# A change to a kernel

A Trainium2 kernel in raw Bass for eight cores. Each change is traced through the code before it is run; then its result is given, and at the end why.

## The inputs

From the reference program:

~~~python
D_MODEL = 1024
BATCH = 8
SEQ = 2048
DEPTH = 4
DEC_BATCH = 8
DEC_SEQ = 64
PAST_LEN = 1024
CHUNK = 64
D_MIX = D_MODEL
D_POOL = D_MIX // 2
D_CONV = D_MIX - D_POOL
POOL_WINDOWS = (2, 4, 8, 16)
N_POOL_GROUPS = len(POOL_WINDOWS)
POOL_GROUP = D_POOL // N_POOL_GROUPS
POOL_STATE = max(POOL_WINDOWS) - 1
N_CONV_HEADS = 8
CONV_HEAD = D_CONV // N_CONV_HEADS
CONV_WIDTH = 3
D_FF = ((8 * D_MODEL // 3 + 127) // 128) * 128
D_IN = D_POOL + 3 * D_CONV
EPS = 1e-6
kernel_name = "hybrid_pool_shortconv_streaming_encoder_step"
def setup_inputs(seed: int = 0) -> dict:
    key = jax.random.key(seed)
    ks = jax.random.split(key, 24)
    f32 = jnp.float32
    def nrm(k, shape, scale):
        return jax.random.normal(k, shape, f32) * scale
    def gain(k, shape):
        return 1.0 + 0.02 * jax.random.normal(k, shape, f32)
    return {
        "x_prompt": nrm(ks[0], (BATCH, SEQ, D_MODEL), 1.0),
        "x_sample": nrm(ks[1], (DEC_BATCH, DEC_SEQ, D_MODEL), 1.0),
        "state_pool": nrm(ks[2], (DEPTH, DEC_BATCH, POOL_STATE, D_POOL), 1.0),
        "state_conv": nrm(ks[3], (DEPTH, DEC_BATCH, CONV_WIDTH - 1, D_CONV), 1.0),
        "state_ffn_conv": nrm(ks[4], (DEPTH, DEC_BATCH, CONV_WIDTH - 1, 2 * D_FF), 1.0),
        "w_in": nrm(ks[5], (DEPTH, D_MODEL, D_IN), D_MODEL ** -0.5),
        "pool_mix": nrm(ks[6], (DEPTH, N_POOL_GROUPS, POOL_GROUP, POOL_GROUP), POOL_GROUP ** -0.5),
        "pool_scale": gain(ks[7], (DEPTH, D_POOL)),
        "conv_w": nrm(ks[8], (DEPTH, CONV_WIDTH, D_CONV), CONV_WIDTH ** -0.5),
        "g_pool_out": gain(ks[9], (DEPTH, D_POOL)),
        "g_conv_out": gain(ks[10], (DEPTH, D_CONV)),
        "w_out": nrm(ks[11], (DEPTH, D_MIX, D_MODEL), D_MIX ** -0.5),
        "g_pre_mix": gain(ks[12], (DEPTH, D_MODEL)),
        "g_post_mix": gain(ks[13], (DEPTH, D_MODEL)),
        "g_pre_ffn": gain(ks[14], (DEPTH, D_MODEL)),
        "g_post_ffn": gain(ks[15], (DEPTH, D_MODEL)),
        "w_up": nrm(ks[16], (DEPTH, D_MODEL, 2 * D_FF), D_MODEL ** -0.5),
        "ffn_conv_w": nrm(ks[17], (DEPTH, CONV_WIDTH, 2 * D_FF), CONV_WIDTH ** -0.5),
        "w_down": nrm(ks[18], (DEPTH, D_FF, D_MODEL), D_FF ** -0.5),
        "g_final": gain(ks[19], (D_MODEL,)),
    }
~~~

## The kernel

This version passes the check below. Parts that the changes do not touch are left out, as marked.

~~~python
import numpy as np
from contextlib import ExitStack
import concourse.bass as bass
import concourse.mybir as mybir
from concourse.bass_utils import run_bass_kernel_spmd
F32 = mybir.dt.float32
BF16 = mybir.dt.bfloat16
ALU = mybir.AluOpType
AF = mybir.ActivationFunctionType
NCORES = 8
L = 4
D = 1024
KT = 8
DFF = 2816
NPAIR = 22
# ... lines 16 to 21 left out
V_PSCALE, V_GPOOL, V_GCONV, V_CW, V_FW = 0, 4, 8, 12, 24
NV_L = 156
NV = L * NV_L
G_PREM, G_POSTM, G_PREF, G_POSTF, G_FIN = 0, 1, 2, 3, 4 * L
# ... lines 26 to 31 left out
    def up(self, key):
        self.n += self.step
        self.at[key] = self.n
        return self.step
class Engine:
# ... lines 37 to 40 left out
    def wait_ge(self, sem, key):
        if self.counting:
            return
        v = sem.at[key]
        if self.seen.get(id(sem), 0) < v:
            self.seen[id(sem)] = v
            self.i.wait_ge(sem.h, v)
# ... lines 48 to 52 left out
class V:
    def __init__(self, t, off, n, dt=F32):
        self.n = n
        w = n if dt == F32 else n // 2
        self.t = t[:, off:off + w] if dt == F32 else t[:, off:off + w].bitcast(BF16)
    def ap(self, lo, hi, p=128):
        assert 0 <= lo < hi <= self.n, (lo, hi, self.n)
        return self.t[0:p, lo:hi]
# ... lines 61 to 102 left out
NSLOT = 12
NXS = 8
NT = 17
# ... lines 106 to 108 left out
NB = 1104
GAP = 1024
ZTILES = ((0, 352), (352, 336), (688, 336), (HB, 368), (HB + 368, 368), (HB + 736, 368))
NPART = 24
FIRST = 6
# ... lines 114 to 121 left out
def parts_of(l):
    if l:
        return [(ci, j) for ci in range(6) for j in ZORDER]
    return [(ci, j) for j in ZORDER for ci in (0, 1)] + [(ci, j) for ci in range(2, 6) for j in ZORDER]
PARTS = [parts_of(l) for l in range(L)]
# ... lines 127 to 150 stand in the diff
DB_TILES = (16,) + tuple(range(8, 16))
DB_PAIRS = (1, 2, 3, 1, 2, 0, 1, 2, 3)
UP_PAIRS = (1, 3, 0, 2)
def norm_order():
    us = [("i", 0, t) for t in range(FIRST)]
    for l in range(L):
        for p in range(NPART):
            us += late_squares(l, p)
        us += [(l, "o", t) for t in range(NT)]
        us += [(l, "d", t) for t in DA_TILES + DB_TILES[:-1]]
    return us + [(L - 1, "d", DB_TILES[-1])]
NORMS = norm_order()
NORM_AT = {u: i for i, u in enumerate(NORMS)}
POSTS = [(l, k, t) for l in range(L) for k in "od" for t in (range(NT) if k == "o" else DA_TILES + DB_TILES)]
POST_AT = {u: i for i, u in enumerate(POSTS)}
USES = NORMS
USE_AT = NORM_AT
def is_final(u):
    return u[:2] == (L - 1, "d")
# ... lines 170 to 189 left out
READ, W_SLOT = slots_of_units()
# ... lines 191 to 193 left out
def build_nc():
# ... lines 195 to 198 left out
    stp_d = nc.dram_tensor("stp", [128, L * 4 * 15], F32, kind="ExternalInput").ap()
    stc_d = nc.dram_tensor("stc", [128, L * 4 * 2], F32, kind="ExternalInput").ap()
    stf_d = nc.dram_tensor("stf", [128, L * 44 * 4], F32, kind="ExternalInput").ap()
    vec_d = nc.dram_tensor("vecs", [128, NV], F32, kind="ExternalInput").ap()
# ... lines 203 to 214 left out
    with es:
        def sbuf(name, n32):
            return es.enter_context(nc.sbuf_tensor("sb_" + name, [128, n32], F32))
        def sem(name, step=1):
            return Sem(es.enter_context(nc.semaphore(name)), step)
# ... lines 220 to 222 left out
        b_g = sbuf("g", 2 * D)
        b_pm = sbuf("pm", 256)
        b_vec = sbuf("vec", NV)
        b_stp = sbuf("stp", L * 4 * 15)
        b_stc = sbuf("stc", L * 4 * 2)
        b_cv = sbuf("cv", L * 4 * 15)
        b_cc = sbuf("cc", L * 4 * 2)
        b_uo = sbuf("uo", L * 44 * 4)
        b_cst = sbuf("cst", 128 + 1 + 64 + 3)
        b_id = sbuf("id", 64)
        b_ss = sbuf("ss", 32)
        b_tp = sbuf("tp", 2 * D)
        b_hs = sbuf("hs", 2 * 512)
        R_N = 4 * NB + NPAIR * NB // 2
        b_r = sbuf("r", R_N)
        ps = es.enter_context(nc.psum_tensor("psum_all", [128, 8 * PBANK], F32))
        Z_MM = sem("z_product")
        PM_MM = sem("pool_mix_product")
        ST_MM = sem("head_mean_squares")
        O_MM = sem("token_tile_product")
        U_MM = sem("up_product")
        T_MM = sem("tile_turned_in_psum")
        D_UNIT = sem("down_unit_read")
        A_Z = sem("z_copied")
        A_TAP = sem("conv_newest_tap")
        A_SQ = sem("head_squares")
# ... lines 249 to 256 stand in the diff
        D_INIT = sem("constants_set")
        D_VEC = sem("gains_folded")
        D_CU = sem("gated_u")
        D_PO = sem("pooled")
        D_TAP = sem("conv_tap")
# ... lines 262 to 265 left out
        D_HST = sem("pre_normed")
# ... lines 267 to 277 left out
        P_KC = sem("conv_rows_kept")
        P_EPS = sem("token_mean_eps")
        P_RT = sem("token_root_g")
        P_GATE = sem("gated")
        W_IN = [sem("weights_in_%d" % k, 16) for k in range(NSLOT)]
# ... lines 283 to 294 stand in the diff
        sems += W_IN + X_IN + X_OUT + H_IN + S_IN + S_OUT + list(G_IN.values())
        xv = [V(b_x, i * D, D) for i in range(NXS)]
        hv = [V(b_h, kt * HW // 2, HW, BF16) for kt in range(KT)]
        h3 = b_h[:, :].bitcast(BF16).rearrange("p (k c) -> p k c", k=KT)
        wslot = [V(b_w, s * UNIT // 2, UNIT, BF16) for s in range(NSLOT)]
        gain = {"post": V(b_g, 0, D), "pre": V(b_g, D, D)}
        vec = V(b_vec, 0, NV)
        pmix = V(b_pm, 0, 512, BF16)
        ones128 = V(b_cst, 0, 128, BF16)
        onesblk = V(b_cst, 64, 128, BF16)
        ident = V(b_id, 0, 128, BF16)
        epsv = V(b_cst, 128, 1)
        halfv = V(b_cst, 193, 1)
        invc = [V(b_cst, 129 + 16 * g, 16) for g in range(4)]
        tmp = [V(b_tp, i * D, D) for i in range(2)]
        tmpj = [V(b_tp, i * D, D, BF16) for i in range(2)]
        hst = [V(b_hs, i * 512, D, BF16) for i in range(2)]
        o = 0
        def take(n, cnt, dt=F32):
            nonlocal o
            w = n if dt == F32 else n // 2
            vs = [V(b_r, o + i * w, n, dt) for i in range(cnt)]
# ... lines 317 to 325 left out
        pooled = take(368, 2, BF16)
        sqc = take(368, 2, BF16)
        sqp = take(368, 2, BF16)
        rts = take(736, 2)
        cat_b_off = R_N - KT * NB // 2
# ... lines 331 to 336 stand in the diff
        act_b = take(NB, NPAIR, BF16)
        assert o <= R_N
        def cat(k, a, n):
            a = cat_col(a)
            return cat_a[k].ap(a, a + n) if a < 1024 else cat_b[k].ap(a - 1024, a - 1024 + n)
        def vcol(l, off):
            c = l * NV_L + off
            return vec.ap(c, c + 1)
        def bank(k, lo, hi, p=128):
            return ps[0:p, k * PBANK + lo:k * PBANK + hi]
        def pair(k, p=128):
            return ps[0:p, k * 2 * PBANK:(k + 1) * 2 * PBANK]
        def ss(u, c, p):
            k = NORM_AT[u] % 8 * 2 + c if c < 2 else 16 + POST_AT[u] % 8 * 2 + c - 2
            return b_ss[0:p, k:k + 1]
        def rows(u):
# ... lines 353 to 362 stand in the diff
            return (D_HT, u) if by_pe(u) else (H_IN[NORM_AT[u] % 2], u)
        def hst_free(u):
            i = NORM_AT[u] - 2
# ... lines 366 to 376 stand in the diff
                up_banks[i, t_] = [(6 + 3 * (2 * i + t_) + b) % 8 for b in range(3)]
        def up_pieces(i, t_):
            ks = up_banks[i, t_]
            out = []
# ... lines 381 to 390 left out
        def up_b(i, t_, sh):
            f = up_slot(1, i, t_)
            out = []
            for c, nbk in up_pieces(i, t_):
                base = up_banks[i, t_][c] * PBANK
                d = b_r[:, f + 368 * c:f + 368 * (c + nbk)]
# ... lines 397 to 402 left out
        def run_pe(pe):
# ... lines 404 to 413 left out
            def turn(u, k):
# ... lines 415 to 418 left out
                pe.wait_ge(D_HST, u)
# ... lines 420 to 423 left out
                m.then_inc(T_MM.h, T_MM.up(u))
            def z_product(l, p, m):
# ... lines 426 to 429 left out
                pe.wait_ge(W_IN[W_SLOT[q]], q)
# ... lines 431 to 436 left out
                mm.then_inc(Z_MM.h, Z_MM.up((l, p, m)))
                if ci == 5 and m % 2:
                    release[q] = (Z_MM, (l, p, m))
            def pool_mix(l, p):
# ... lines 441 to 446 left out
                pe.i.matmul(bank(k, 0, n), pmix.ap(j * 128, j * 128 + 128), pooled[p % 2].ap(0, n),
                            start=True, stop=True).then_inc(PM_MM.h, PM_MM.up((l, p)))
            def mean_squares(l, p):
# ... lines 450 to 452 left out
                pe.wait_ge(A_SQ, (l, p, 0))
                pe.i.matmul(bank(0, 0, n), onesblk.ap(0, 128), sqc[p % 2].ap(0, n), start=True, stop=True)
                pe.wait_ge(A_SQ, (l, p, 1))
                pe.i.matmul(bank(1, 0, n), ones128.ap(0, 128), sqp[p % 2].ap(0, n),
                            start=True, stop=True).then_inc(ST_MM.h, ST_MM.up((l, p)))
            def out_product(u, k):
# ... lines 459 to 467 left out
                for kt in range(KT):
                    q = unit_no(l, "o", kt // 2)
                    pe.wait_ge(W_IN[W_SLOT[q]], q)
# ... lines 471 to 475 left out
                m.then_inc(O_MM.h, O_MM.up(u))
# ... lines 477 to 479 left out
            def down_product(u, k, give_back):
# ... lines 481 to 486 left out
                for ui in range(NPAIR // 2):
                    q = unit_no(l, "d" + blk, ui)
                    pe.wait_ge(W_IN[W_SLOT[q]], q)
# ... lines 490 to 496 left out
                    if give_back and ui < NPAIR // 2 - 1:
                        m.then_inc(D_UNIT.h, D_UNIT.up(q))
                        release[q] = (D_UNIT, q)
                m.then_inc(O_MM.h, O_MM.up(u))
                if give_back:
                    release[q] = (O_MM, u)
            def up_product_a(l, i, t_):
# ... lines 504 to 506 left out
                pe.wait_ge(W_IN[W_SLOT[q]], q)
# ... lines 508 to 514 left out
                m.then_inc(U_MM.h, U_MM.up((l, "a", i, t_)))
                if t_:
                    release[q] = (U_MM, (l, "a", i, 1))
            def up_product_b(l, i, t_):
                q = unit_no(l, "ub", i)
                w = wslot[W_SLOT[q]]
                pe.wait_ge(W_IN[W_SLOT[q]], q)
# ... lines 522 to 530 left out
                m.then_inc(U_MM.h, U_MM.up((l, "b", i, t_)))
# ... lines 532 to 535 left out
            for l in range(L):
                for p in range(NPART):
# ... lines 538 to 552 left out
                    for u in out_tile(l, p):
                        out_product(u, 3)
                mean_squares(l, NPART - 2)
                pool_mix(l, NPART - 1)
                turn_of = 0
                for i in range(NPAIR):
                    for t_ in range(2):
# ... lines 560 to 562 left out
                        if i == 0 and t_ == 0:
                            mean_squares(l, NPART - 1)
                    for u in up_tiles({k: (t,) for k, t in UP_STEPS.items()}, l, i):
                        out_product(u, UP_PAIRS[turn_of % 4])
                        turn_of += 1
                for t in DA_TILES:
                    down_product((l, "d", t), UP_PAIRS[turn_of % 4], t == DA_TILES[-1])
                    turn_of += 1
                for i in range(NPAIR):
                    up_product_b(l, i, 0)
                    up_product_b(l, i, 1)
                for t, k in zip(DB_TILES, DB_PAIRS):
# ... lines 575 to 590 stand in the diff
                if POST_AT[u] >= 2:
                    act.wait_ge(D_ADD, POSTS[POST_AT[u] - 2])
                act.i.activation(out=tmpj[POST_AT[u] % 2].ap(0, D, p), in_=pair(pairs_of[u], p), func=AF.Square,
                                 scale=1.0 / 32, accum_out=ss(u, 2, p)).then_inc(A_SSQ.h, A_SSQ.up((u, "post")))
            def squares_pre(u):
                p = rows(u)
                x = slot_of(u)
                if u[0] == "i":
# ... lines 599 to 610 stand in the diff
                act.wait_ge(P_HV, (l, p))
                if p >= 2:
                    act.wait_ge(D_PO, (l, p - 2))
                act.i.activation(out=vb[p % 2].ap(16, 16 + n), in_=bank(0, 0, n),
                                 func=AF.Copy).then_inc(A_Z.h, A_Z.up((l, p, 0)))
                act.wait_ge(Z_MM, (l, p, 1))
                if p >= 2:
                    act.wait_ge(D_CU, (l, p - 2))
                act.i.activation(out=gcs[p % 2].ap(0, n), in_=bank(1, 0, n),
                                 func=AF.Copy).then_inc(A_Z.h, A_Z.up((l, p, 1)))
            def conv_squares(l, p):
                n = ZTILES[PARTS[l][p][0]][1]
                if p >= 2:
                    act.wait_ge(ST_MM, (l, p - 2))
                act.wait_ge(D_MB, (l, p))
                act.i.activation(out=sqc[p % 2].ap(0, n), in_=ca[p % 3].ap(0, n),
                                 func=AF.Square).then_inc(A_SQ.h, A_SQ.up((l, p, 0)))
            def pool_squares(l, p):
                ci, j = PARTS[l][p]
                n = ZTILES[ci][1]
                act.wait_ge(PM_MM, (l, p))
                act.i.activation(out=sqp[p % 2].ap(0, n), in_=bank(4 + p % 2, 0, n), func=AF.Square,
                                 scale=vcol(l, V_PSCALE + j)).then_inc(A_SQ.h, A_SQ.up((l, p, 1)))
            def newest_tap(l, p):
# ... lines 635 to 639 left out
                act.i.activation(out=ca[p % 3].ap(0, n), in_=cub[p % 2].ap(2, 2 + n), func=AF.Copy,
                                 scale=vcol(l, V_CW + 8 + j)).then_inc(A_TAP.h, A_TAP.up((l, p)))
            def head_logs(l, p):
                n = ZTILES[PARTS[l][p][0]][1]
                act.wait_ge(ST_MM, (l, p))
                if p >= 2:
                    act.wait_ge(D_FIN, (l, p - 2, 0))
                src = ps[:, 0:2 * PBANK].rearrange("p (b c) -> p b c", c=PBANK)[:, :, 0:n]
                act.i.activation(out=rts[p % 2].ap(0, 2 * n).rearrange("p (b c) -> p b c", c=n), in_=src, func=AF.Ln,
                                 bias=epsv.ap(0, 1)).then_inc(A_LN.h, A_LN.up((l, p)))
            def head_roots(l, p):
                r = rts[p % 2].ap(0, 2 * ZTILES[PARTS[l][p][0]][1])
                act.wait_ge(A_LN, (l, p))
                act.i.activation(out=r, in_=r, func=AF.Exp, scale=-0.5).then_inc(A_RT.h, A_RT.up((l, p)))
            def up_taps_a(l, i, t_):
                f = up_slot(0, i, t_)
                act.wait_ge(U_MM, (l, "a", i, t_))
                if i >= 2:
                    act.wait_ge(P_GATE, (l, "a", i - 2))
                act.i.activation(out=b_r[:, f:f + 1024], in_=pair(ua_pair[l, i, t_]), func=AF.Copy,
                                 scale=vcol(l, V_FW + 88 + i + NPAIR * t_)).then_inc(A_UT.h, A_UT.up((l, "a", i, t_)))
            def up_taps_b(l, i, t_):
                jt = i + NPAIR * t_
                act.wait_ge(U_MM, (l, "b", i, t_))
# ... lines 664 to 667 left out
                act.wait_ge(S_IN[2], 0)
# ... lines 669 to 673 left out
                for d, src in up_b(i, t_, 0):
                    m = act.i.activation(out=d, in_=src, func=AF.Copy, scale=vcol(l, V_FW + 88 + jt))
                m.then_inc(A_UT.h, A_UT.up((l, "b", i, t_)))
            def silu(l, blk, i):
# ... lines 678 to 680 left out
                g = b_r[:, f:f + n]
                act.i.activation(out=g, in_=g, func=AF.Silu).then_inc(A_SILU.h, A_SILU.up((l, blk, i)))
            for t in range(FIRST):
                squares_pre(("i", 0, t))
            act.wait_ge(VEC_IN, 0)
            act.wait_ge(D_INIT, 0)
            for l in range(L):
                act.wait_ge(VEC_IN, min(l, 1))
                for p in range(NPART):
                    if p:
                        for u in out_tile(l, p - 1):
                            squares_post(u)
                    z_copies(l, p)
                    if p >= 2:
                        head_logs(l, p - 2)
                    newest_tap(l, p)
                    if p >= 2:
                        head_roots(l, p - 2)
                    if p:
                        conv_squares(l, p - 1)
# ... lines 701 to 723 stand in the diff
                squares_post((l, "d", DA_TILES[-1]))
                for i in range(NPAIR):
                    up_taps_b(l, i, 0)
                    if i == 0:
                        squares_pre((l, "d", DA_TILES[-1]))
                    up_taps_b(l, i, 1)
                    silu(l, "b", i)
                for t in DB_TILES[:-1]:
                    squares_post((l, "d", t))
                    squares_pre((l, "d", t))
                squares_post((l, "d", DB_TILES[-1]))
            squares_pre((L - 1, "d", DB_TILES[-1]))
        def run_dve(dve):
# ... lines 737 to 758 stand in the diff
                dve.i.tensor_tensor(x, x, tv, ALU.add).then_inc(D_ADD.h, D_ADD.up(u))
            def turned_copy(u, k):
                a, p = tile_col(u[2])
                dve.wait_ge(T_MM, u)
                src = pair(k).rearrange("p (k c) -> p k c", k=KT)[:, :, 0:p]
                dve.i.tensor_copy(h3[:, :, a:a + p], src).then_inc(D_HT.h, D_HT.up(u))
            def older_taps(l, p):
# ... lines 766 to 768 left out
                dve.wait_ge(A_TAP, (l, p))
                dve.wait_ge(P_HC, (l, p))
                dve.i.scalar_tensor_tensor(c, cu.ap(1, 1 + n), vcol(l, V_CW + 4 + j), c, ALU.mult,
                                           ALU.add).then_inc(D_TAP.h, D_TAP.up((l, p, 1)))
                dve.wait_ge(D_TAP, (l, p, 1))
                dve.i.scalar_tensor_tensor(c, cu.ap(0, n), vcol(l, V_CW + j), c, ALU.mult,
                                           ALU.add).then_inc(D_TAP.h, D_TAP.up((l, p, 0)))
            def pooling(l, p):
                ci, j = PARTS[l][p]
                n = ZTILES[ci][1]
                dve.wait_ge(P_SUM, (l, p))
                if p >= 2:
                    dve.wait_ge(PM_MM, (l, p - 2))
                dve.i.scalar_tensor_tensor(pooled[p % 2].ap(0, n), Tfin[p % 2].ap(0, n), 1.0 / (2 << j),
                                           vb[p % 2].ap(16, 16 + n), ALU.mult,
                                           ALU.subtract).then_inc(D_PO.h, D_PO.up((l, p)))
            def conv_gate(l, p):
                n = ZTILES[PARTS[l][p][0]][1]
                c = ca[p % 3].ap(0, n)
                dve.wait_ge(Z_MM, (l, p, 3))
                dve.wait_ge(D_TAP, (l, p, 0))
                dve.i.tensor_tensor(c, bank(3, 0, n), c, ALU.mult).then_inc(D_MB.h, D_MB.up((l, p)))
            def head_norm(l, p, pool):
                ci, j = PARTS[l][p]
                a, n = ZTILES[ci]
                dve.wait_ge(A_RT, (l, p))
                if pool:
                    dst, src, g = cat(j, a, n), bank(4 + p % 2, 0, n), V_GPOOL
                else:
                    dst, src, g = cat(4 + j, a, n), ca[p % 3].ap(0, n), V_GCONV
                dve.i.scalar_tensor_tensor(dst, src, vcol(l, g + j), rts[p % 2].ap(pool * n, pool * n + n),
                                           ALU.mult, ALU.mult).then_inc(D_FIN.h, D_FIN.up((l, p, pool)))
            def gated_u(l, p):
# ... lines 802 to 804 left out
                dve.wait_ge(Z_MM, (l, p, 2))
                dve.wait_ge(A_Z, (l, p, 1))
                if p >= 2:
                    dve.wait_ge(P_KC, (l, p - 2))
                    dve.wait_ge(A_TAP, (l, p - 2))
# ... lines 810 to 816 left out
                dve.wait_ge(S_IN[1], 0)
                dve.wait_ge(D_TAP, (l, p, 2))
                dve.i.tensor_copy(cu.ap(q, q + 2), b_stc[:, o2:o2 + 2]).then_inc(D_CU.h, D_CU.up((l, p)))
            def up_older_taps_a(l, i, t_):
                f = up_slot(0, i, t_)
                jt = i + NPAIR * t_
                base = ua_pair[l, i, t_] * 2 * PBANK
                dve.wait_ge(A_UT, (l, "a", i, t_))
                d = b_r[:, f + 1:f + 1024]
                dve.i.scalar_tensor_tensor(d, ps[:, base:base + 1023], vcol(l, V_FW + 44 + jt), d, ALU.mult,
                                           ALU.add).then_inc(D_UTAP.h, D_UTAP.up((l, "a", i, t_, 0)))
                dve.wait_ge(D_UTAP, (l, "a", i, t_, 0))
                d = b_r[:, f + 2:f + 1024]
                dve.i.scalar_tensor_tensor(d, ps[:, base:base + 1022], vcol(l, V_FW + jt), d, ALU.mult,
                                           ALU.add).then_inc(D_UTAP.h, D_UTAP.up((l, "a", i, t_, 1)))
# ... lines 832 to 841 left out
            dve.i.memset(ident.ap(0, 128), 1.0).then_inc(D_INIT.h, D_INIT.up("id"))
            dve.i.memset(ones128.ap(0, 128), 1.0 / 128)
            dve.i.memset(onesblk.ap(0, 128), 0.0).then_inc(D_INIT.h, D_INIT.up("blk"))
            dve.wait_ge(D_INIT, "blk")
            dve.i.memset(onesblk.ap(0, 64, 64), 1.0 / 64)
            dve.i.memset(onesblk.t[64:128, 64:128], 1.0 / 64)
            for g in range(4):
                w = 2 << g
                dve.i.memset(invc[g].ap(0, 16), 1.0).then_inc(D_INIT.h, D_INIT.up(("inv", g)))
                dve.wait_ge(D_INIT, ("inv", g))
# ... lines 852 to 855 left out
            dve.i.memset(epsv.ap(0, 1), EPS).then_inc(D_INIT.h, D_INIT.up(0))
# ... lines 857 to 862 left out
            pre_norm(("i", 0, 3))
            pre_norm(("i", 0, 4))
            turned_copy(("i", 0, 3), 2)
            pre_norm(("i", 0, 5))
# ... lines 867 to 893 stand in the diff
                            turned_copy(u, 3)
# ... lines 895 to 924 stand in the diff
                        pre_norm((l, "d", DA_TILES[-1]))
# ... lines 926 to 933 stand in the diff
            def weights(n):
                for _ in range(n):
                    q = issued[0]
                    if q == L * NU:
                        return
                    issued[0] += 1
                    if q >= NSLOT and not pool.counting:
                        pool.wait_ge(*release[READ[q - NSLOT]])
                    k = W_SLOT[q]
                    pool.i.dma_start(out=wslot[k].ap(0, UNIT),
                                     in_=wts_d[unit_source(q)]).then_inc(W_IN[k].h, W_IN[k].up(q))
            def pool_mix_in(l):
                if l:
                    pool.wait_ge(PM_MM, (l - 1, NPART - 1))
                pool.i.dma_start(out=pmix.ap(0, 512), in_=pm_d[l]).then_inc(PM_IN.h, PM_IN.up(l))
            def root(u, which):
                p = rows(u)
                c = 2 if which == "post" else 0
                pool.wait_ge(A_SSQ, (u, which))
                pool.i.tensor_tensor(ss(u, c + 1, p), ss(u, c, p), epsv.ap(0, 1, p),
                                     ALU.add).then_inc(P_EPS.h, P_EPS.up((u, which)))
                pool.wait_ge(P_EPS, (u, which))
                pool.i.tensor_tensor(ss(u, c + 1, p), ss(u, c + 1, p), halfv.ap(0, 1, p),
                                     ALU.pow).then_inc(P_RT.h, P_RT.up((u, which)))
# ... lines 958 to 960 left out
            def pool_history(l, p):
                ci, j = PARTS[l][p]
                o15 = (l * 4 + j) * 15
                if p == 0 and l:
                    pool.wait_ge(O_MM, (l - 1, "d", DB_TILES[-1]))
# ... lines 966 to 984 left out
            def keep_pool_rows(l, p):
# ... lines 986 to 989 left out
                pool.wait_ge(A_Z, (l, p, 0))
                e = 16 + (n if ci < 5 else GAP - 736)
                if ci == 5:
                    pool.wait_ge(S_IN[0], 0)
                    pool.i.tensor_copy(v.ap(e + 1, e + 16),
                                       b_stp[:, o15:o15 + 15]).then_inc(P_IN.h, P_IN.up((l, p)))
# ... lines 996 to 1009 left out
            def sums(l, p):
# ... lines 1011 to 1014 left out
                if p or l:
                    pool.wait_ge(P_SUM, (l, p - 1) if p else (l - 1, NPART - 1))
# ... lines 1017 to 1031 left out
                if ci == 0:
                    t16 = Tfin[p % 2].ap(0, 16)
                    m = pool.i.tensor_tensor(t16, t16, invc[j].ap(0, 16), ALU.mult)
                m.then_inc(P_SUM.h, P_SUM.up((l, p)))
            def gate(l, blk, i):
# ... lines 1037 to 1041 left out
                pool.i.tensor_tensor(dst, b_r[:, g:g + n], b_r[:, v:v + n],
                                     ALU.mult).then_inc(P_GATE.h, P_GATE.up((l, blk, i)))
            pool.wait_ge(D_INIT, "id")
            ida = ident.ap(0, 128)
            pool.i.affine_select(ida, ida, [[1, 128]], ALU.is_equal, 0.0, base=0,
# ... lines 1047 to 1059 stand in the diff
                    conv_history(l, 0)
                for p in range(NPART):
                    for u in late_norms(l, p):
                        root(u, "pre")
                    if p:
                        for u in out_squares(l, p - 1):
                            root(u, "pre")
                        for u in out_tile(l, p - 1):
                            root(u, "post")
                    keep_pool_rows(l, p)
                    if p + 1 < NPART:
                        pool_history(l, p + 1)
                    sums(l, p)
# ... lines 1073 to 1097 stand in the diff
                    gate(l, "a", i)
                    weights(1)
                for t in DA_TILES[:-1]:
                    root((l, "d", t), "post")
                    root((l, "d", t), "pre")
                weights(11)
                root((l, "d", DA_TILES[-1]), "post")
                root((l, "d", DA_TILES[-1]), "pre")
                for i in range(NPAIR):
                    gate(l, "b", i)
                    weights(1)
                for t in DB_TILES[:-1]:
                    root((l, "d", t), "post")
                    root((l, "d", t), "pre")
                weights(11)
                root((l, "d", DB_TILES[-1]), "post")
            root((L - 1, "d", DB_TILES[-1]), "pre")
        def run_sp(sp):
            def load_gain(slot, row, key):
                sp.i.dma_start(out=gain[slot].ap(0, D), in_=gain_d[row:row + 1, :].broadcast_to([128, D])).then_inc(
                    G_IN[slot].h, G_IN[slot].up(key))
            def load_x(k):
# ... lines 1120 to 1122 left out
                p, x = rows(u), slot_of(u)
                if k >= NXS:
                    w = USES[k - NXS]
                    if w[0] != "i":
                        sp.wait_ge(X_OUT[x], w)
                    if not is_final(w):
                        sp.wait_ge(D_HST, w)
                if k < 2 * NT:
                    src = rows_of(u[2], xp_d, xs_d)
                else:
                    src = res_d[u[2], 0:p, :]
                    w = (u[0], "o", u[2]) if u[1] == "d" else (u[0] - 1, "d", u[2])
                    sp.wait_ge(X_OUT[slot_of(w)], w)
                sp.i.dma_start(out=xv[x].ap(0, D, p), in_=src).then_inc(X_IN[x].h, X_IN[x].up(u))
            def store_x(u):
                p, x = rows(u), slot_of(u)
                if is_final(u):
                    sp.wait_ge(D_Y, u)
                    dst = rows_of(u[2], yp_d, ys_d)
                else:
                    sp.wait_ge(D_ADD, u)
                    dst = res_d[u[2], 0:p, :]
                sp.i.dma_start(out=dst, in_=xv[x].ap(0, D, p)).then_inc(X_OUT[x].h, X_OUT[x].up(u))
# ... lines 1146 to 1153 stand in the diff
                    k = NORM_AT[u] % 2
# ... lines 1155 to 1188 stand in the diff
                load_gain("post", 4 * l + G_POSTF, (l, "d"))
                load_gain("pre", 4 * (l + 1) + G_PREM if l + 1 < L else G_FIN, (l, "d"))
                if l == L - 1:
                    sp.wait_ge(P_KC, (l, NPART - 1))
                    for k, (d, b) in enumerate(((opool_d[0], b_cv), (opool_d[1], b_stp), (oconv_d[0], b_cc),
                                                (oconv_d[1], b_stc))):
                        sp.i.dma_start(out=d, in_=b[:, :]).then_inc(S_OUT[k].h, S_OUT[k].up(0))
                for t in DA_TILES + DB_TILES[:-1]:
                    normed((l, "d", t))
            sp.wait_ge(A_UT, (L - 1, "b", NPAIR - 1, 1))
            sp.i.dma_start(out=offn_d, in_=b_uo[:, :]).then_inc(S_OUT[4].h, S_OUT[4].up(0))
            normed((L - 1, "d", DB_TILES[-1]))
            for k in range(5):
                sp.wait_ge(S_OUT[k], 0)
            for u in USES[-NXS:]:
                sp.wait_ge(X_OUT[slot_of(u)], u)
        for run in (run_pe, run_act, run_dve, run_pool, run_sp):
            run(Engine(Dry(), True))
        for x in sems:
# ... lines 1208 to 1269 left out
~~~

## The check

Each version is built for the chip and then run in the instruction-level simulator with its race detector on. The run must end, and the outputs must be finite and agree with the reference within bounds. A version can fail by a data race, a semaphore race, a deadlock, NaN or inf, wrong values, a read of memory that it has not written, or a refusal by the build. The simulator fills memory that was never written with NaN and refuses most reads of bytes that still belong to an earlier tile. The race detector takes semaphore waits and drains, with what follows from them, as order. Queue order serves between TensorE's matmuls and transposes, except in the row-tile case below; on another engine it does not order a compute instruction's write after an earlier compute instruction's read, whatever the distance. It also counts as data races, when nothing orders them, two engines on one PSUM bank and 32-partition quadrant, reads included; two matmuls from different row tiles of one tiling mode into one bank and quadrant; and two Pool instructions in which different Q7 cores both read or both write the same 16 partitions, the cores being counted from each operand's start partition. A wait on an engine's compute instruction covers its earlier compute instructions. Most reads of SBUF or PSUM bytes last written under another tensor's name are refused, padding included.

## Change 1, to the kernel above

~~~diff
--- before.py
+++ after.py
@@ -127,24 +127,23 @@
 PART_AT = [{cj: p for p, cj in enumerate(PARTS[l])} for l in range(L)]
 MIX_STEPS = [(12, 13, 14, 15, 16, 17, 18, 19, 20, 21, 22, 23)] + [(7, 8, 11, 12, 13, 15, 16, 17, 19, 20, 22, 23)] * 3
 NMIX = 12
-UP_STEPS = {1: 12, 2: 13, 3: 14, 4: 15, 5: 16}
-O_FREED = 6
-UP_POSTS = {0: (11,), 2: (12,), 3: (13,), 4: (14,), 5: (15,), 6: (16,)}
-UP_SQUARES = {0: (10,), 1: (11,), 2: (12,), 3: (13,), 4: (14,), 5: (15,), 6: (16,)}
-UP_NORMS = {0: (9, 10), 1: (11,), 2: (12,), 3: (13,), 4: (14,), 5: (15,), 6: (16,)}
+UP_STEPS = {1: 12, 3: 13, 5: 14, 7: 15, 9: 16}
+O_FREED = 10
+UP_POSTS = {0: (11,), 2: (12,), 4: (13,), 6: (14,), 8: (15,), 10: (16,)}
+UP_NORMS = {0: (10,), 1: (11,), 2: (12,), 4: (13,), 6: (14,), 8: (15,), 10: (16,)}
 def out_tile(l, p):
     return [(l, "o", t) for t, s in enumerate(MIX_STEPS[l]) if s == p]
 def out_squares(l, p):
+    return [(l, "o", t) for t in range(NMIX - 1) if MIX_STEPS[l][t + 1] == p]
+def out_norms(l, p):
     return [(l, "o", t) for t in range(NMIX - 2) if MIX_STEPS[l][t + 2] == p]
-def out_norms(l, p):
-    return [(l, "o", t) for t in range(NMIX - 3) if MIX_STEPS[l][t + 3] == p]
 def up_tiles(table, l, i):
     return [(l, "o", t) for t in table.get(i, ())]
-INIT_STEPS = {2: 6, 3: 7, 4: 8, 5: 9, 6: 10, 7: 11, 8: 12, 9: 13, 10: 14, 11: 15, 12: 16}
+INIT_STEPS = {5: (6,), 6: (7,), 7: (8,), 8: (9,), 9: (10,), 10: (11,), 11: (12,), 12: (13, 14), 13: (15, 16)}
 def late_squares(l, p):
     if l == 0:
-        return [("i", 0, INIT_STEPS[p])] if p in INIT_STEPS else []
-    return [(l - 1, "d", 15)] if p == 1 else []
+        return [("i", 0, t) for t in INIT_STEPS.get(p, ())]
+    return [(l - 1, "d", 15)] if p == 5 else []
 def late_norms(l, p):
     return late_squares(l, p - 1) if p else []
 DA_TILES = tuple(range(8))
@@ -249,8 +248,6 @@
         A_LN = sem("head_log")
         A_RT = sem("head_roots")
         A_SSQ = sem("token_squares")
-        A_TLN = sem("token_log")
-        A_TRT = sem("token_root")
         A_UT = sem("up_newest_tap")
         A_SILU = sem("silu_done")
         A_ST = sem("state_in_psum")
@@ -283,12 +280,12 @@
         X_IN = [sem("x_in_%d" % k, 16) for k in range(NXS)]
         X_OUT = [sem("x_out_%d" % k, 16) for k in range(NXS)]
         H_IN = [sem("tile_turned_%d" % k, 16) for k in range(2)]
-        G_IN = {k: sem("gain_in_" + k, 16) for k in ("post", "pre")}
+        G_IN = {k: sem("gain_in_" + k, 16) for k in ("post", "pre", "first")}
         PM_IN = sem("pool_mix_in", 16)
         VEC_IN = sem("vectors_in", 16)
         S_IN = [sem("state_in_%d" % k, 16) for k in range(3)]
         S_OUT = [sem("state_out_%d" % k, 16) for k in range(5)]
-        sems = [Z_MM, PM_MM, ST_MM, O_MM, U_MM, T_MM, D_UNIT, A_Z, A_TAP, A_SQ, A_LN, A_RT, A_SSQ, A_TLN, A_TRT,
+        sems = [Z_MM, PM_MM, ST_MM, O_MM, U_MM, T_MM, D_UNIT, A_Z, A_TAP, A_SQ, A_LN, A_RT, A_SSQ,
                 D_HT, A_UT, A_SILU, D_INIT, D_VEC, D_CU, D_PO, D_TAP, D_MB, D_FIN, D_POST, D_ADD, D_HST, D_Y, D_HALO,
                 A_ST, D_UTAP, P_ID, P_HV, P_HC, P_IN, P_LEV, P_SUM, P_KV, P_KC, P_EPS, P_RT, P_GATE, PM_IN,
                 VEC_IN]
@@ -331,6 +328,7 @@
         assert o <= cat_b_off, (o, cat_b_off)
         o = cat_b_off
         cat_b = take(NB, KT, BF16)
+        gain["first"] = V(b_r, cat_b_off, D)
         o = 4 * 1024
         act_a = take(1024, NPAIR, BF16)
         o = 4 * NB
@@ -353,10 +351,6 @@
             return 64 if u[2] == 16 else 128
         release = {}
         pairs_of = {}
-        def rooted(u, which):
-            if u[0] == "i" and u[2] < FIRST:
-                return A_TRT, (u, which)
-            return P_RT, (u, which)
         def by_pe(u):
             return u[0] == "i" and u[2] < TURNED
         def turned(u):
@@ -366,11 +360,9 @@
             if i < 0:
                 return None
             w = NORMS[i]
-            if is_final(w):
-                return (A_SSQ, (w, "pre"))
             return (T_MM, w) if by_pe(w) else (H_IN[i % 2], w)
         def gain_of(u):
-            return ("pre", "i" if u[0] == "i" else u[:2])
+            return ("first", 0) if u[0] == "i" else ("pre", u[:2])
         up_banks = {}
         for i in range(NPAIR):
             for t_ in range(2):
@@ -575,16 +567,6 @@
                     down_product((l, "d", t), k, t == DB_TILES[-1])
         ua_pair = {}
         def run_act(act):
-            def root(u, which):
-                p = rows(u)
-                c = 2 if which == "post" else 0
-                act.wait_ge(D_INIT, 0)
-                act.wait_ge(A_SSQ, (u, which))
-                act.i.activation(out=ss(u, c + 1, p), in_=ss(u, c, p), func=AF.Ln,
-                                 bias=epsv.ap(0, 1, p)).then_inc(A_TLN.h, A_TLN.up((u, which)))
-                act.wait_ge(A_TLN, (u, which))
-                act.i.activation(out=ss(u, c + 1, p), in_=ss(u, c + 1, p), func=AF.Exp,
-                                 scale=-0.5).then_inc(A_TRT.h, A_TRT.up((u, which)))
             def squares_post(u):
                 p = rows(u)
                 act.wait_ge(O_MM, u)
@@ -599,12 +581,8 @@
                     act.wait_ge(X_IN[x], u)
                 else:
                     act.wait_ge(D_ADD, u)
-                if hst_free(u) is not None:
-                    act.wait_ge(*hst_free(u))
-                act.i.activation(out=hst[NORM_AT[u] % 2].ap(0, D, p), in_=xv[x].ap(0, D, p), func=AF.Square,
+                act.i.activation(out=tmpj[(POST_AT[u] if u in POST_AT else u[2]) % 2].ap(0, D, p), in_=xv[x].ap(0, D, p), func=AF.Square,
                                  scale=1.0 / 32, accum_out=ss(u, 0, p)).then_inc(A_SSQ.h, A_SSQ.up((u, "pre")))
-                if rooted(u, "pre")[0] is A_TRT:
-                    root(u, "pre")
             def z_copies(l, p):
                 n = ZTILES[PARTS[l][p][0]][1]
                 act.wait_ge(Z_MM, (l, p, 0))
@@ -701,23 +679,22 @@
                         pool_squares(l, p - 1)
                     for u in late_squares(l, p) + out_squares(l, p):
                         squares_pre(u)
-                for u in out_tile(l, NPART - 1):
-                    squares_post(u)
-                head_logs(l, NPART - 2)
-                head_roots(l, NPART - 2)
                 conv_squares(l, NPART - 1)
-                pool_squares(l, NPART - 1)
                 for i in range(NPAIR):
+                    for u in up_tiles(UP_POSTS, l, i):
+                        squares_post(u)
+                    if i == 0:
+                        head_logs(l, NPART - 2)
+                        head_roots(l, NPART - 2)
+                        pool_squares(l, NPART - 1)
                     up_taps_a(l, i, 0)
                     if i == 0:
                         head_logs(l, NPART - 1)
                         head_roots(l, NPART - 1)
+                    for u in up_tiles(UP_POSTS, l, i):
+                        squares_pre(u)
                     up_taps_a(l, i, 1)
                     silu(l, "a", i)
-                    if i in UP_STEPS:
-                        squares_post((l, "o", UP_STEPS[i]))
-                    for u in up_tiles(UP_SQUARES, l, i):
-                        squares_pre(u)
                 for t in DA_TILES[:-1]:
                     squares_post((l, "d", t))
                     squares_pre((l, "d", t))
@@ -737,22 +714,27 @@
             def pre_norm(u):
                 p = rows(u)
                 x = xv[slot_of(u)].ap(0, D, p)
-                dve.wait_ge(*rooted(u, "pre"))
+                dve.wait_ge(P_RT, (u, "pre"))
                 g, key = gain_of(u)
                 dve.wait_ge(G_IN[g], key)
                 if is_final(u):
                     dve.i.scalar_tensor_tensor(x, x, ss(u, 1, p), gain[g].ap(0, D, p), ALU.mult,
                                                ALU.mult).then_inc(D_Y.h, D_Y.up(u))
                 else:
+                    if hst_free(u) is not None:
+                        dve.wait_ge(*hst_free(u))
                     dve.i.scalar_tensor_tensor(hst[NORM_AT[u] % 2].ap(0, D, p), x, ss(u, 1, p), gain[g].ap(0, D, p),
                                                ALU.mult, ALU.mult).then_inc(D_HST.h, D_HST.up(u))
             def post_norm(u):
                 p = rows(u)
-                dve.wait_ge(*rooted(u, "post"))
+                dve.wait_ge(P_RT, (u, "post"))
                 dve.wait_ge(G_IN["post"], u[:2])
                 tv = tmp[POST_AT[u] % 2].ap(0, D, p)
                 dve.i.scalar_tensor_tensor(tv, pair(pairs_of[u], p), ss(u, 3, p), gain["post"].ap(0, D, p),
                                            ALU.mult, ALU.mult).then_inc(D_POST.h, D_POST.up(u))
+            def residual(u):
+                p = rows(u)
+                tv = tmp[POST_AT[u] % 2].ap(0, D, p)
                 x = xv[slot_of(u)].ap(0, D, p)
                 dve.wait_ge(X_IN[slot_of(u)], u)
                 dve.wait_ge(D_POST, u)
@@ -867,27 +849,30 @@
             turned_copy(("i", 0, 4), 3)
             turned_copy(("i", 0, 5), 2)
             v3 = b_vec[:, :].rearrange("p (l c) -> p l c", l=L)
-            for k, (lo, hi) in enumerate(((0, 1), (1, L))):
-                sg = v3[:, lo:hi, V_GPOOL:V_GPOOL + 4]
-                dve.wait_ge(VEC_IN, k)
-                dve.i.tensor_tensor(sg, sg, v3[:, lo:hi, V_PSCALE:V_PSCALE + 4],
-                                    ALU.mult).then_inc(D_VEC.h, D_VEC.up(k))
-            dve.wait_ge(D_VEC, 1)
             for l in range(L):
+                if l < 2:
+                    lo, hi = ((0, 1), (1, L))[l]
+                    sg = v3[:, lo:hi, V_GPOOL:V_GPOOL + 4]
+                    dve.wait_ge(VEC_IN, l)
+                    dve.i.tensor_tensor(sg, sg, v3[:, lo:hi, V_PSCALE:V_PSCALE + 4],
+                                        ALU.mult).then_inc(D_VEC.h, D_VEC.up(l))
+                    dve.wait_ge(D_VEC, l)
                 for p in range(NPART):
                     if p:
                         older_taps(l, p - 1)
+                        pooling(l, p - 1)
+                        conv_gate(l, p - 1)
                     if p >= 3:
                         head_norm(l, p - 3, 1)
                     if p:
-                        pooling(l, p - 1)
-                        conv_gate(l, p - 1)
+                        for u in out_tile(l, p - 1):
+                            post_norm(u)
                     gated_u(l, p)
+                    if p >= 3:
+                        head_norm(l, p - 3, 0)
                     if p:
                         for u in out_tile(l, p - 1):
-                            post_norm(u)
-                    if p >= 3:
-                        head_norm(l, p - 3, 0)
+                            residual(u)
                     for u in late_norms(l, p):
                         pre_norm(u)
                         if by_pe(u):
@@ -895,30 +880,34 @@
                     for u in out_norms(l, p):
                         pre_norm(u)
                 older_taps(l, NPART - 1)
-                head_norm(l, NPART - 3, 1)
                 pooling(l, NPART - 1)
                 conv_gate(l, NPART - 1)
+                head_norm(l, NPART - 3, 1)
                 head_norm(l, NPART - 3, 0)
-                head_norm(l, NPART - 2, 1)
-                head_norm(l, NPART - 2, 0)
                 for i in range(NPAIR):
+                    if i == 0:
+                        head_norm(l, NPART - 2, 1)
+                        head_norm(l, NPART - 2, 0)
                     for u in up_tiles(UP_POSTS, l, i):
                         post_norm(u)
+                        residual(u)
                     up_older_taps_a(l, i, 0)
                     if i == 0:
                         head_norm(l, NPART - 1, 1)
                         head_norm(l, NPART - 1, 0)
-                    up_older_taps_a(l, i, 1)
                     for u in up_tiles(UP_NORMS, l, i):
                         pre_norm(u)
+                    up_older_taps_a(l, i, 1)
                     if i == 2:
                         dve.wait_ge(*turned((l, "o", 7)))
                         dve.i.tensor_copy(h3[:, :, HB - 2:HB],
                                           h3[:, :, 1022:1024]).then_inc(D_HALO.h, D_HALO.up(l))
                 for t in DA_TILES[:-1]:
                     post_norm((l, "d", t))
+                    residual((l, "d", t))
                     pre_norm((l, "d", t))
                 post_norm((l, "d", DA_TILES[-1]))
+                residual((l, "d", DA_TILES[-1]))
                 for i in range(NPAIR):
                     up_older_taps_b(l, i, 0)
                     if i == 0:
@@ -926,8 +915,10 @@
                     up_older_taps_b(l, i, 1)
                 for t in DB_TILES[:-1]:
                     post_norm((l, "d", t))
+                    residual((l, "d", t))
                     pre_norm((l, "d", t))
                 post_norm((l, "d", DB_TILES[-1]))
+                residual((l, "d", DB_TILES[-1]))
             pre_norm((L - 1, "d", DB_TILES[-1]))
         def run_pool(pool):
             issued = [0]
@@ -1047,13 +1038,14 @@
                                  channel_multiplier=-1).then_inc(P_ID.h, P_ID.up(0))
             pool.wait_ge(X_IN[0], ("i", 0, 0))
             weights(2)
+            for t in range(3):
+                root(("i", 0, t), "pre")
             pool_history(0, 0)
             conv_history(0, 0)
-            pool.wait_ge(X_IN[3], ("i", 0, 3))
+            for t in range(3, FIRST):
+                root(("i", 0, t), "pre")
             pool_mix_in(0)
-            weights(2)
-            pool.wait_ge(X_IN[5], ("i", 0, 5))
-            weights(4)
+            weights(6)
             for l in range(L):
                 if l:
                     pool_history(l, 0)
@@ -1073,25 +1065,22 @@
                     keep_conv_rows(l, p)
                     if p + 1 < NPART:
                         conv_history(l, p + 1)
-                    if l == 0 and p == 2:
-                        weights(4)
+                    if l == 0 and 6 <= p < 10:
+                        weights(1)
                     if p > 20:
-                        weights(2)
+                        weights(1)
                 for u in out_squares(l, NPART - 1):
                     root(u, "pre")
-                for u in out_tile(l, NPART - 1):
-                    root(u, "post")
-                weights(2)
+                weights(1)
                 if l + 1 < L:
                     pool_mix_in(l + 1)
                 for i in range(NPAIR):
                     if i == 15:
                         pool.wait_ge(O_MM, (l, "o", NT - 1))
-                    if i == O_FREED:
-                        weights(4)
-                    if i in UP_STEPS:
-                        root((l, "o", UP_STEPS[i]), "post")
-                    for u in up_tiles(UP_SQUARES, l, i):
+                    if O_FREED + 2 <= i < O_FREED + 10:
+                        weights(1)
+                    for u in up_tiles(UP_POSTS, l, i):
+                        root(u, "post")
                         root(u, "pre")
                     if i == 0:
                         pool.wait_ge(D_FIN, (l, NPART - 1, 0))
@@ -1146,8 +1135,6 @@
             def normed(u):
                 if u[0] == "i" and USE_AT[u] >= 2:
                     load_x(USE_AT[u] + NXS - 2)
-                if u[0] != "i":
-                    store_x(u)
                 if not is_final(u) and not by_pe(u):
                     sp.wait_ge(D_HST, u)
                     a, p = tile_col(u[2])
@@ -1155,34 +1142,37 @@
                     sp.i.dma_start_transpose(out=h3[:, :, a:a + p], in_=hst[k].ap(0, D, p)).then_inc(
                         H_IN[k].h, H_IN[k].up(u))
                 if u[0] != "i":
+                    store_x(u)
                     load_x(USE_AT[u] + NXS - 2)
             load_x(0)
-            load_gain("pre", G_PREM, "i")
+            load_gain("first", G_PREM, 0)
             load_x(1)
             load_x(2)
             sp.i.dma_start(out=vec.ap(0, NV_L), in_=vec_d[:, 0:NV_L]).then_inc(VEC_IN.h, VEC_IN.up(0))
+            sp.wait_ge(W_IN[0], 0)
             load_x(3)
             load_x(4)
             load_x(5)
-            sp.i.dma_start(out=vec.ap(NV_L, NV), in_=vec_d[:, NV_L:NV]).then_inc(VEC_IN.h, VEC_IN.up(1))
-            sp.wait_ge(W_IN[3], 3)
+            sp.wait_ge(W_IN[5], 5)
             load_x(6)
             load_x(7)
             for t in range(FIRST):
                 normed(("i", 0, t))
+            sp.i.dma_start(out=vec.ap(NV_L, NV), in_=vec_d[:, NV_L:NV]).then_inc(VEC_IN.h, VEC_IN.up(1))
             load_gain("post", G_POSTM, (0, "o"))
-            for k, (b, d) in enumerate(((b_stp, stp_d), (b_stc, stc_d), (b_uo, stf_d))):
-                sp.i.dma_start(out=b[:, :], in_=d).then_inc(S_IN[k].h, S_IN[k].up(0))
+            load_gain("pre", G_PREF, (0, "o"))
             for l in range(L):
                 for p in range(NPART):
                     for u in late_squares(l, p):
                         normed(u)
-                        last = u
-                if l:
+                if l == 0:
+                    for k, (b, d) in enumerate(((b_stp, stp_d), (b_stc, stc_d), (b_uo, stf_d))):
+                        sp.i.dma_start(out=b[:, :], in_=d).then_inc(S_IN[k].h, S_IN[k].up(0))
+                else:
                     sp.wait_ge(D_POST, (l - 1, "d", DB_TILES[-1]))
                     load_gain("post", 4 * l + G_POSTM, (l, "o"))
-                sp.wait_ge(D_HST, last)
-                load_gain("pre", 4 * l + G_PREF, (l, "o"))
+                    sp.wait_ge(D_HST, (l - 1, "d", DB_TILES[-1]))
+                    load_gain("pre", 4 * l + G_PREF, (l, "o"))
                 for t in range(NT):
                     normed((l, "o", t))
                 sp.wait_ge(D_POST, (l, "o", NT - 1))
~~~

### Trace

1. The diff, hunk by hunk.
 - Step tables: `UP_STEPS`, `O_FREED`, `UP_POSTS`, `UP_NORMS`, `INIT_STEPS`. `out_squares` and `out_norms` come one tile sooner, and late squares move to steps 5 to 13.
 - Semaphores `A_TLN` and `A_TRT` are removed; `G_IN["first"]` is added.
 - `gain["first"]` is placed at `b_r[cat_b_off:]`, 1024 fp32 words.
 - `rooted` goes, so every root runs on Pool. `hst_free` loses its final case.
 - `squares_pre` writes its junk to `tmpj` instead of `hst` and drops the `hst_free` wait, which `pre_norm` takes over.
 - ACT's up-phase order changes.
 - DVE: `post_norm` is split into `post_norm` and `residual`; `pooling`, `conv_gate` and `head_norm` are reordered; the gain fold is split by layer.
 - Pool: initial roots are added, and weight issue is respread.
 - SP: the transpose goes before the store; gain, vector and state loads move.

2. Weights.
 - The start issued 2+2+4 and then 4 at p = 2. It now issues 2+6 and then one at each of p = 6..9, so 12 units both times.
 - Per layer before: 2·3+2 in the late mix, 4 at `O_FREED`, 22, 11, 22, 11, which is 78.
 - Per layer now: 3+1, then 8 at i = 12..19, then 22, 11, 22, 11, again 78.
 - The slot map in `slots_of_units` is left out. The totals agree.

3. `gain["first"]`: does it collide with cat_b?
 - R_N = 4416 + 12144 = 16560, and cat_b_off = 16560 − 4416 = 12144. The gain covers words 12144 to 13167, inside `cat_b[0]` and `cat_b[1]`.
 - In layer 0, ci = 3 begins at p = 12 and its j = 1 part is p = 14, so `head_norm(0, 14, 1)`, at DVE step 17, is the first to write there.
 - The last initial `pre_norm` comes at step 14, from `INIT_STEPS[13] = (15, 16)`. This is a write after a read on DVE, so queue order does not serve.
 - `older_taps(0, 14)` at step 15 has `dve.wait_ge(D_TAP, (l, p, 1))` on an instruction issued after those pre-norms. A wait on an engine's compute instruction covers its earlier compute instructions, so this one closes.

4. Gains on SP.
 - `load_gain("pre", G_PREF, (0, "o"))` fills a slot with no earlier reader.
 - For l ≥ 1 the wait is D_HST of (l−1, "d", 15), and `DB_TILES[-1]` is 15, the last reader of that gain. Closed.

5. Order of norms. At layer 0 step 14, DVE runs (i,15), (i,16) and then (0,"o",0), since `MIX_STEPS[0][2]` is 14. That matches `NORMS`, where the late units precede the "o" units. D_HST is counted in the same order.

6. The new Pool roots: who writes `epsv` and `halfv` before the first one?
 - Pool now runs `pool.wait_ge(D_INIT, "id")`, the `affine_select`, `pool.wait_ge(X_IN[0], ("i", 0, 0))`, `weights(2)`, then `root(("i", 0, 0), "pre")`.
 - That root waits A_SSQ and then reads `epsv.ap(0, 1, p)`; its body is printed whole and has no D_INIT wait.
 - DVE writes `epsv` with `memset(epsv.ap(0, 1), EPS).then_inc(... D_INIT.up(0))`, which comes after "id", "blk" and the four "inv" keys. A wait for "id" does not cover it.
 - Could A_SSQ carry the order? ACT's `squares_pre(("i", 0, t))` waits only X_IN, and `act.wait_ge(D_INIT, 0)` stands after all six squares. X_IN comes from SP's `load_x(0)`, issued first with no DVE wait.
 - The removed ACT root held exactly `act.wait_ge(D_INIT, 0)`. It went with the block, and nothing took its place on Pool.
 - So the DVE write of `epsv` and the Pool read at the first root are unordered. In time the memsets probably finish long before x lands, so NaN is unlikely, but no semaphore orders the pair.
 - The write of `halfv` is in a left-out line. The finding does not need it.

7. `squares_pre` into `tmpj`: can it hit a live `tmp`?
 - `tmp[0]` is words 0..1023 of `b_tp`, and `tmpj[0]` is words 0..511 of the same bytes. For "o" and "d" units the square waits `D_ADD` of its own u, so `residual` has read tmp by then. For "i" units it waits only X_IN and uses `u[2] % 2`.
 - Layer 0, ACT step 13: `out_tile(0, 12)` gives `squares_post((0,"o",0))`, POST_AT 0. Then come z copies, `head_logs(11)`, `newest_tap(13)`, `head_roots(11)`, `conv_squares(12)`, `pool_squares(12)`, and then squares of (i,15) into `tmpj[1]` and of (i,16) into `tmpj[0]`.
 - DVE step 13: `post_norm((0,"o",0))` writes `tmp[0]`; then `gated_u(13)` and `head_norm(10, 0)`; then `residual((0,"o",0))` reads `tmp[0]`.
 - What does ACT wait on before (i,16)? D_MB(12) is signalled by `conv_gate(12)`, before `post_norm`. PM_MM(12) rests on D_PO(12), also before. `newest_tap(13)` needs gated u of part 13, and its wait lines are left out. Even D_CU(13) is signalled before the residual.
 - D_ADD of (0,"o",0) is first waited by the next square, (0,"o",0) itself, after (i,16) was issued. X_IN of (i,16) follows D_HST of (i,8), far earlier.
 - Hence ACT's write to `tmpj[0]`, partitions 0..63, and DVE's read of `tmp[0]` are unordered. The read may even see junk.

8. The first six squares put (i,0), (i,2) and (i,4) in `tmpj[0]` with no wait between them. The printed rule names a write after a read on one engine; whether two such writes are flagged is not stated. Nothing more is drawn from it.

9. Removing the `hst_free` wait from ACT leaves `hst` written only by DVE's `pre_norm`, which waits T_MM or H_IN of two norms earlier. That one closes. The final unit has no hst write, so its dropped case is sound.

10. Weighing. The `epsv` pair is met first, at the very first root, and holds on every schedule because no chain of waits joins DVE's memset to Pool's read. The `tmp[0]` pair at layer 0 step 13 is a second, independent one. Both are data accesses, not semaphore increments. No cyclic wait was found in the printed order. The forecast is a data race, reported first at the Pool root's read of `epsv`.

Verdict before the run: it fails with a data race (chance of passing: 4 in 100).

### Result

The version failed with a data race.

~~~text
RaceCondition: Single-core race (core 0)
READ(sb_cst) without proper synchronization with prior op WRITE(sb_cst) which is DVE instruction #38, but this READ is only synchronized with DVE instructions through #1.
Prior Instruction I-4949 : DVE Memset out=[dt.float32@sb_cst_set+128:[[196, 128], [1, 1]]] mode=Const constant=897988541  update:S[constants_set]++1
Current Instruction I-9314 :  PL TensorTensor out=[dt.float32@sb_ss_set+1:[[32, 128], [1, 1]]] in=[dt.float32@sb_ss_set:[[32, 128], [1, 1]], dt.float32@sb_cst_set+128:[[196, 128], [1, 1]]] op=AluOpType.add  update:S[token_mean_eps]++1
~~~

## Trying a fix

Trace step 6 found it: DVE instruction #38 is the `epsv` memset at word 128 of `sb_cst`; the Pool add is the first `root`, ordered only through #1, the "id" memset. A repair supplies `D_INIT` 0 before that root. Step 7's junk race and step 8's repeated junk writes need mending too.

~~~diff
--- before.py
+++ after.py
@@ -582,6 +582,8 @@
                 else:
                     act.wait_ge(D_ADD, u)
-                act.i.activation(out=tmpj[(POST_AT[u] if u in POST_AT else u[2]) % 2].ap(0, D, p), in_=xv[x].ap(0, D, p), func=AF.Square,
+                act.i.activation(out=tmpj[POST_AT[u] % 2 if u in POST_AT else 1].ap(0, D, p), in_=xv[x].ap(0, D, p), func=AF.Square,
                                  scale=1.0 / 32, accum_out=ss(u, 0, p)).then_inc(A_SSQ.h, A_SSQ.up((u, "pre")))
+                if u[0] == "i":
+                    act.wait_ge(A_SSQ, (u, "pre"))
             def z_copies(l, p):
                 n = ZTILES[PARTS[l][p][0]][1]
@@ -1039,4 +1041,5 @@
             pool.wait_ge(X_IN[0], ("i", 0, 0))
             weights(2)
+            pool.wait_ge(D_INIT, 0)
             for t in range(3):
                 root(("i", 0, t), "pre")
~~~

The Pool wait covers `epsv` and, likely, `halfv`. Initial squares now use only `tmpj[1]`, whose first DVE write comes after the `A_SSQ` of (0,"o",1), at step 14; `tmp[0]` is left to (0,"o",0). The wait after each initial square orders the junk writes on ACT and closes no cycle. The risk is a fault hidden by the first one, in the left-out turns, bank waits or weight slots that the new step tables feed. Chance of passing: 57 in 100.

The patched version passed the check.

The run confirms that the three edits, in two hunks, together pass the check; the patched version was not run on a chip. The Pool wait cures the reported fault. The junk-buffer edits closed pairs that no message had named and no run tested alone. The wait right after each initial square is stricter than the junk writes need; a wait before the next junk write would do. That `halfv` is covered guesses at a left-out line.

## Why change 1 failed

The rule that decides is the Trainium skill's: its architecture page says that engines run in parallel and synchronize only through semaphores.

In the kernel before the change the first six roots were ACT's, guarded by their own `D_INIT` wait. Pool's first root, of tile 6, came at step 3, and the `A_SSQ` it waits for was raised after ACT's `act.wait_ge(D_INIT, 0)`, so that wait carried the order.

A chip has the same missing order; a Pool read ahead of the memset would take stale bytes. Whether the timing ever allows that is not run.

The trace in hindsight. The forecast was right, and by the right cause. Step 6 decided it, and it holds: it set the "id" wait against the later memset and found the removed ACT wait.

Step 7's second race, an initial square's junk in `tmpj[0]` against the residual's read of `tmp[0]`, was not reported in the failing run, which stopped at `epsv`. The patched version does not have that pair, because its initial squares use `tmpj[1]`. Step 8's doubt about junk writes without a wait is what its added `A_SSQ` wait addresses; no message names it, and no run shows whether it would be flagged. Step 7 leans on left-out waits of `newest_tap`, step 2 on a left-out slot map.

To carry over. When work moves from one engine to another, list the waits that stood in the deleted body and check that the new engine's reads are ordered after the last write of every constant it reads, by its own wait or through a chain of waits; a wait for an earlier count of the same semaphore does not give that order.
